# A change to a kernel

A Trainium2 kernel in Tile for eight cores. Each change is traced through the code before it is run; then its result is given, and at the end why.

## The inputs

From the reference program:

~~~python
D_MODEL = 2048
BATCH = 1
SEQ = 256
DEPTH = 1
MEM_LEN = 256
CHUNK = 64
EPS = 1e-6
GLA_HEADS = 4
GLA_DK = D_MODEL // 16
GLA_DV = D_MODEL // 8
GLA_QK = GLA_HEADS * GLA_DK
GLA_V = GLA_HEADS * GLA_DV
GLA_RANK = 16
GLA_TAU = 16.0
GDN_HEADS = 8
GDN_DK = D_MODEL // 16
GDN_DV = D_MODEL // 16
GDN_QK = GDN_HEADS * GDN_DK
GDN_V = GDN_HEADS * GDN_DV
CONV_W = 4
XA_HEADS = 4
XA_DH = D_MODEL // 8
XA_W = XA_HEADS * XA_DH
N_BRANCH = 3
D_FF = ((8 * D_MODEL // 3 + 255) // 256) * 256
IN_SIZES = (GLA_QK, GLA_QK, GLA_V, GLA_RANK, GLA_V,
            2 * GDN_QK + GDN_V, GDN_HEADS, GDN_HEADS, GDN_V,
            XA_W, N_BRANCH * D_MODEL)
W_IN_COLS = sum(IN_SIZES)
kernel_name = "hybrid_gla_gdn_memxattn_macaron"
~~~

The reference program's inputs, by name, type and shape, before any split over the cores:

~~~text
x: bfloat16 [1, 256, 2048]
mem: bfloat16 [1, 256, 2048]
n_ffn1_pre: bfloat16 [1, 2048]
w_ffn1_gu: bfloat16 [1, 2048, 11264]
w_ffn1_down: bfloat16 [1, 5632, 2048]
n_ffn1_post: bfloat16 [1, 2048]
n_mix_pre: bfloat16 [1, 2048]
w_in: bfloat16 [1, 2048, 14368]
gla_w_lr2: bfloat16 [1, 16, 512]
gla_b_lr: bfloat16 [1, 512]
gla_norm: bfloat16 [1, 256]
gdn_conv: bfloat16 [1, 4, 3072]
gdn_a_log: bfloat16 [1, 8]
gdn_dt_bias: bfloat16 [1, 8]
gdn_norm: bfloat16 [1, 128]
mem_norm: bfloat16 [1, 2048]
w_mem_kv: bfloat16 [1, 2048, 2048]
w_up_gla: bfloat16 [1, 1024, 2048]
w_up_gdn: bfloat16 [1, 1024, 2048]
w_up_xa: bfloat16 [1, 1024, 2048]
w_out: bfloat16 [1, 2048, 2048]
n_mix_post: bfloat16 [1, 2048]
n_ffn2_pre: bfloat16 [1, 2048]
w_ffn2_gu: bfloat16 [1, 2048, 11264]
w_ffn2_down: bfloat16 [1, 5632, 2048]
n_ffn2_post: bfloat16 [1, 2048]
~~~

## The kernel

This version passes the check below.

~~~python
import ml_dtypes
import numpy as np
import concourse.bass as bass
from concourse import mybir
BF = mybir.dt.bfloat16
F32 = mybir.dt.float32
OP = mybir.AluOpType
AF = mybir.ActivationFunctionType
AX = mybir.AxisListType
GROUPS = [list(range(8))]
D = 2048
EPS = 1e-6
FF = 5632
FC = 704
SQ = 128 ** -0.5
BIG = float(2.0 ** 52)
DEPTH = 4
ALL = ("core_a", "core_b", "hbm")
def input_shard_spec():
    return {
        "w_ffn1_down": (None, ALL, None),
        "w_ffn2_down": (None, ALL, None),
        "w_out": (None, ALL, None),
        "w_mem_kv": (None, None, ALL),
        "w_up_gla": (None, None, ALL),
        "w_up_gdn": (None, None, ALL),
        "w_up_xa": (None, None, ALL),
    }
def _constants():
    i = np.arange(128)
    j, f = i[:, None], i[None, :]
    eye = (j == f)
    upper = (j <= f)
    same16 = (j // 16) == (f // 16)
    def off_upper(b):
        return ((j // (2 * b)) == (f // (2 * b))) & ((j // b) % 2 == 0) & ((f // b) % 2 == 1)
    mats = [
        eye,
        upper,
        np.ones((128, 128)),
        -1.0 * (same16 & (j > f)),
        -1.0 * (same16 & (j < f)),
        off_upper(16),
        off_upper(32),
        off_upper(64),
    ]
    return np.concatenate([np.asarray(m, np.float32) for m in mats], axis=1).astype(ml_dtypes.bfloat16)
def kernel(tc, ins, outs):
    nc = tc.nc
    out = outs[0]
    PE, DVE, ACT, POOL, SP = nc.tensor, nc.vector, nc.scalar, nc.gpsimd, nc.sync
    def tt(o, a, b, op, eng=None):
        return (eng or DVE).tensor_tensor(out=o, in0=a, in1=b, op=op)
    def ts(o, a, s1, s2, op0, op1=None, eng=None):
        if op1 is None:
            return (eng or DVE).tensor_scalar(out=o, in0=a, scalar1=s1, scalar2=None, op0=op0)
        return (eng or DVE).tensor_scalar(out=o, in0=a, scalar1=s1, scalar2=s2, op0=op0, op1=op1)
    def stt(o, a, s, b, op0, op1):
        return DVE.scalar_tensor_tensor(out=o, in0=a, scalar=s, in1=b, op0=op0, op1=op1)
    tab = {"load": None, "acts": []}
    def order(after, before):
        tc.add_manual_dep(
            after.ins, before.ins.name,
            mybir.DependencyInfo(mybir.DependencyClass.NoSync, mybir.DependencyReason.SCHED_ONLY),
            reason="table")
    def table(name):
        ld = ACT.preload_act_table_set(name)
        for a in tab["acts"]:
            order(ld, a)
        tab["load"], tab["acts"] = ld, []
    def act(o, a, f, **kw):
        r = ACT.activation(out=o, in_=a, func=f, **kw)
        if f in (AF.Exp, AF.Ln, AF.Silu):
            order(r, tab["load"])
            tab["acts"].append(r)
        return r
    def mm(o, l, r, start=True, stop=True):
        return PE.matmul(o, lhsT=l, rhs=r, start=start, stop=stop)
    def rsqrt(o, a, scale=1.0, tmp=None):
        t = o if tmp is None else tmp
        act(t, a, AF.Ln, scale=scale, bias=epsc[:])
        act(o, t, AF.Exp, scale=-0.5)
    def sigmoid(o, a, shape):
        n = int(np.prod(shape[1:]))
        t = T("sgt", [128, 384], F32)[0:shape[0], 0:n]
        if len(shape) == 3:
            t = t.rearrange("p (a b) -> p a b", a=shape[1])
        ts(t, a, -40.0, None, OP.max)
        act(t, t, AF.Exp, scale=-1.0)
        act(t, t, AF.Ln, bias=1.0)
        act(o, t, AF.Exp, scale=-1.0)
    pools = [
        tc.sbuf_pool(name="sb", bufs=1),
        tc.psum_pool(name="acc", bufs=4),
        tc.psum_pool(name="sm", bufs=4),
    ]
    sb = pools[0].__enter__()
    accp = pools[1].__enter__()
    smp = pools[2].__enter__()
    def T(name, shape, dt=BF, tag=None, **kw):
        return sb.tile(shape, dt, name=name, tag=tag or name, **kw)
    def acc(shape, dt=F32):
        return accp.tile(shape, dt, name="acc", tag="acc")
    def small(shape, dt=F32):
        return smp.tile(shape, dt, name="sm", tag="sm")
    epsc = T("epsc", [128, 1], F32)
    DVE.memset(epsc[:], EPS)
    cp = POOL.partition_id()
    ps_ = SP.partition_id()
    pv = DVE.partition_id()
    wd = []
    def wdma(o, i):
        d = SP.dma_start(out=o, in_=i)
        if len(wd) >= DEPTH:
            tc.add_manual_dep(
                d.ins, wd[-DEPTH].ins.name,
                mybir.DependencyInfo(mybir.DependencyClass.Sync, mybir.DependencyReason.DATA),
                reason="pace")
        wd.append(d)
        return d
    table("natural_log_exp_and_others")
    xt = [T("xt%d" % t, [128, D]) for t in range(2)]
    for t in range(2):
        wdma(xt[t][:], ins["x"][0, t * 128:(t + 1) * 128, :])
    cst = T("cst", [128, 8, 128])
    cdram = nc.inline_tensor(_constants(), name="cmats")
    POOL.dma_start(out=cst[:].rearrange("p a b -> p (a b)"), in_=cdram[:, :])
    vrow = T("vrow", [112, 128])
    for n, k in enumerate(("n_ffn1_pre", "n_ffn1_post", "n_mix_pre", "mem_norm", "n_mix_post", "n_ffn2_pre", "n_ffn2_post")):
        POOL.dma_start(out=vrow[n * 16:(n + 1) * 16, :], in_=ins[k][0, :].rearrange("(r c) -> r c", c=128))
    hg, eh = cp // 2, cp % 2
    v2 = T("v2", [16, 128])
    DVE.memset(v2[:], 0.0)
    for s in range(3):
        POOL.dma_start(out=v2[4 * s:4 * s + 4, :], in_=ins["gdn_conv"][0, :, bass.ds(cp * 128 + s * 1024, 128)])
    POOL.dma_start(out=v2[12:13, :], in_=ins["gla_b_lr"][0:1, bass.ds(hg * 128, 128)])
    POOL.dma_start(out=v2[13:14, :], in_=ins["gla_norm"][0:1, bass.ds(eh * 128, 128)])
    POOL.dma_start(out=v2[14:15, :], in_=ins["gdn_norm"][0:1, :])
    wlr2 = T("wlr2", [16, 128])
    POOL.dma_start(out=wlr2[:], in_=ins["gla_w_lr2"][0, :, bass.ds(hg * 128, 128)])
    gsc = T("gsc", [128, 2])
    POOL.dma_start(out=gsc[:, 0:1], in_=ins["gdn_a_log"][0, bass.ds(cp, 1)].partition_broadcast(128))
    POOL.dma_start(out=gsc[:, 1:2], in_=ins["gdn_dt_bias"][0, bass.ds(cp, 1)].partition_broadcast(128))
    xo = T("xo", [32, D], tag="wup1")
    for h in range(2):
        POOL.dma_start(out=xo[16 * h:16 * h + 16, :], in_=ins["x"][0, bass.ds(cp * 16 + h * 128, 16), :])
    def load_gu(w, name):
        wgu = [T("%s%d" % (name, g), [128, 4, 2, FC], tag="g%d" % g) for g in range(4)]
        for kt in range(16):
            wdma(wgu[kt // 4][:, kt % 4], w[0, kt * 128:(kt + 1) * 128, :].rearrange("p (g c) -> p g c", g=2)[:, :, bass.ds(ps_ * FC, FC)])
        return wgu
    wgu = load_gu(ins["w_ffn1_gu"], "wgu")
    wdn = T("wdn", [128, 6, D], tag="N")
    for k in range(5):
        wdma(wdn[:, k, :], ins["w_ffn1_down"][0, k * 128:(k + 1) * 128, :])
    wdma(wdn[0:64, 5, :], ins["w_ffn1_down"][0, 640:704, :])
    memt = [None, None]
    eye, upper, ones = cst[:, 0, :], cst[:, 1, :], cst[:, 2, :]
    nb16l = cst[:, 3, :]
    mstack = cst[:, 4:8, :]
    f32c = T("f32c", [128, 3, 128], F32)
    DVE.tensor_copy(f32c[:], cst[:, 0:3, :])
    eyef, upperf, onesf = f32c[:, 0, :], f32c[:, 1, :], f32c[:, 2, :]
    onD = T("onD", [128, 3, 128])
    DVE.memset(onD[:, 0, :], 1.0 / D)
    DVE.memset(onD[:, 1, :], 1.0 / 256)
    DVE.memset(onD[:, 2, :], 1.0 / 128)
    pt = small([128, 128], BF)
    PE.transpose(pt[:, 0:112], vrow[:], eye[0:112, 0:112])
    vcol = T("vcol", [128, 112], F32)
    DVE.tensor_copy(vcol[:], pt[:, 0:112])
    pre1, post1, premix, gmem, postmix, pre2, post2 = (vcol[:, 16 * n:16 * n + 16] for n in range(7))
    xw = T("xw", [128, 16, 256], tag="A8")
    def transposed(dst, src, gains):
        for g in range(4):
            p = small([128, 4, 256], BF)
            for d in range(4):
                k = 4 * g + d
                for t in range(2):
                    PE.transpose(p[:, d, t * 128:(t + 1) * 128], src[t][:, k * 128:(k + 1) * 128], eye)
            for d in range(4):
                k = 4 * g + d
                if d % 2 == 0:
                    ts(dst[:, k, :], p[:, d, :], gains[:, k:k + 1], None, OP.mult)
                else:
                    act(dst[:, k, :], p[:, d, :], AF.Copy, scale=gains[:, k:k + 1])
    transposed(xw, xt, pre1)
    def row_stats(src, name):
        col = T(name + "c", [128, 2], F32)
        row = T(name + "r", [128, 256], F32, tag="rowst")
        for t in range(2):
            junk = T("junk", [128, D], BF, tag="wup0")
            act(junk[:], src[t][:], AF.Square, accum_out=col[:, t:t + 1])
        rsqrt(col[:], col[:], scale=1.0 / D)
        p = small([128, 256])
        for t in range(2):
            cb = T("cb", [128, 128], F32, tag="yw", bufs=2)
            ts(cb[:], onesf, col[:, t:t + 1], None, OP.mult)
            mm(p[:, t * 128:(t + 1) * 128], cb[:], eyef)
        DVE.tensor_copy(row[:], p[:])
        return col, row
    _, rB = row_stats(xt, "rx")
    table("silu_and_others")
    ts(post1, post1, 0.5, None, OP.mult)
    ts(post2, post2, 0.5, None, OP.mult)
    p2 = small([128, 128], BF)
    PE.transpose(p2[:, 0:16], v2[:], eye[0:16, 0:16])
    v2c = T("v2c", [128, 16], F32)
    DVE.tensor_copy(v2c[:], p2[:, 0:16])
    blr, glan, gdnn = v2c[:, 12:13], v2c[:, 13:14], v2c[:, 14:15]
    ts(v2c[:, 13:15], v2c[:, 13:15], SQ, None, OP.mult)
    dg = T("dg", [128, 12, 128])
    for n in range(12):
        ts(dg[:, n, :], eye, v2c[:, n:n + 1], None, OP.mult)
    dtc = T("dtc", [128, 1], F32)
    DVE.tensor_copy(dtc[:], gsc[:, 1:2])
    xoT = T("xoT", [128, 16, 32])
    p3 = small([128, 16, 32], BF)
    for k in range(16):
        PE.transpose(p3[:, k, :], xo[:, k * 128:(k + 1) * 128], eye[0:32, 0:32])
    DVE.tensor_copy(xoT[:], p3[:])
    def wg(kt, m, g):
        return wgu[kt // 4][:, kt % 4, g, m * 128:(m + 1) * 128]
    def pack_tail(name):
        wtl = T(name, [128, 16, 2, 64], tag="w_r")
        for g in range(4):
            DVE.tensor_copy(wtl[:, 4 * g:4 * g + 4], wgu[g][:, :, :, 640:704])
        return lambda kt: wtl[:, kt].rearrange("p g c -> p (g c)")
    actT = T("actT", [128, 6, 256])
    def ffn1_gu():
        pairs = [acc([128, 2, 256]) for _ in range(4)] + [small([128, 2, 256])]
        tail = small([128, 256])
        def step(m, kt):
            if m < 5:
                for g in range(2):
                    mm(pairs[m][:, g, :], wg(kt, m, g), xw[:, kt, :],
                       start=kt == 0 and g == 0, stop=kt == 15 and g == 1)
            else:
                mm(tail[:], wtail(kt), xw[:, kt, :], start=kt == 0, stop=kt == 15)
        wtail = pack_tail("wtl")
        for kt in range(12):
            for m in range(5):
                step(m, kt)
        for m in range(6):
            for kt in range(12 if m < 5 else 0, 16):
                step(m, kt)
        for m in range(6):
            gs = T("gs", [128, 256], F32, tag="yw", bufs=2)
            us = T("us", [128, 256], BF, tag="sq", bufs=2)
            if m < 5:
                tt(gs[:], pairs[m][:, 0, :], rB[:], OP.mult)
                act(gs[:], gs[:], AF.Silu)
                tt(us[:], pairs[m][:, 1, :], rB[:], OP.mult)
                tt(actT[:, m, :], gs[:], us[:], OP.mult)
            else:
                tt(gs[:], tail[:], rB[:], OP.mult)
                act(gs[0:64], gs[0:64], AF.Silu)
                tt(actT[0:64, 5, :], gs[0:64], gs[64:128], OP.mult)
    def down(h, wk):
        ps = [acc([128, 4, 128]) for _ in range(4)]
        def step(k, d):
            r = 64 if k == 5 else 128
            mm(ps[d // 4][:, d % 4, :], wk(k)[0:r, d * 128:(d + 1) * 128], actT[0:r, k, h * 128:(h + 1) * 128],
               start=k == 0 and d % 4 == 0, stop=k == 4 and d % 4 == 3)
        for k in (0, 1, 2, 3, 5):
            for d in range(16):
                step(k, d)
        for d in range(16):
            step(4, d)
        return ps
    snd = [T("snd%d" % h, [128, 8, 256]) for h in range(2)]
    rcv = [T("rcv%d" % h, [128, 8, 256]) for h in range(2)]
    def exchange(dst, src, mode, pat, h):
        with tc.collective(replica_groups=GROUPS, shared_outs=[dst], sems=1, stream="s%d" % h) as cc:
            (r,) = cc.sems
            inc = cc.remote_dma_broadcast_einops(dst, src, remote_sem=r, **{mode: pat})
            cc.wait_inc(r, inc, acquire=[dst])
    def scatter(h, ps):
        for b in range(4):
            o = snd[h][:].rearrange("p r (d t) -> p d r t", d=16)[:, 4 * b:4 * b + 4]
            i = ps[b][:].rearrange("p d (r t) -> p d r t", r=8)
            if b % 2 == 0:
                DVE.tensor_copy(o, i)
            else:
                ACT.copy(o, i)
        exchange(rcv[h][:], snd[h][:], "rearrange", "R p S f -> S p R f", h)
    usnd = [T("usnd%d" % h, [128, 256]) for h in range(2)]
    uu = [[T("u%d_%d" % (s, h), [128, 8, 256], tag="u%d" % h) for h in range(2)] for s in range(2)]
    def b16(col):
        return col.unsqueeze(2).broadcast_to([128, 16, 16])
    def rtok(r):
        return r.unsqueeze(1).broadcast_to([128, 16, 16])
    def rms_row(sq, n, mat):
        p = small([128, 16])
        for d in range(16):
            mm(p[:], mat, sq[:, d * 16:(d + 1) * 16], start=d == 0, stop=d == 15)
        r = T("rr", [128, 16], F32, bufs=4)
        rsqrt(r[:], p[:])
        return r
    def post(h, wpost, res, hnew):
        y = small([128, 256])
        for r in range(8):
            mm(y[:], eye, rcv[h][:, r, :], start=r == 0, stop=r == 7)
        sq = T("sq", [128, 256], BF, bufs=2)
        act(sq[:], y[:], AF.Square)
        yw = T("yw", [128, 16, 16], F32, bufs=2)
        tt(yw[:], y[:].rearrange("p (d t) -> p d t", d=16), b16(wpost), OP.mult)
        r = rms_row(sq, 16, onD[:, 0, :])
        tt(yw[:], yw[:], rtok(r[:]), OP.mult)
        tt(hnew, yw[:], res, OP.add)
    def prenorm(h, hcur, wpre, dst):
        sq = T("sq2", [128, 16, 16], BF, tag="sq", bufs=2)
        act(sq[:], hcur, AF.Square)
        hw = T("hw", [128, 16, 16], F32, tag="yw", bufs=2)
        tt(hw[:], hcur, b16(wpre), OP.mult)
        r = rms_row(sq[:].rearrange("p d t -> p (d t)"), 16, onD[:, 0, :])
        tt(usnd[h][:].rearrange("p (d t) -> p d t", d=16), hw[:], rtok(r[:]), OP.mult)
        exchange(dst[:], usnd[h][:], "repeat", "R p f -> S p R f", h)
    h1 = [T("h1_%d" % h, [128, 16, 16], F32) for h in range(2)]
    h2 = [T("h2_%d" % h, [128, 16, 16], F32) for h in range(2)]
    ffn1_gu()
    table("natural_log_exp_and_others")
    for h in range(2):
        ps = down(h, lambda k: wdn[:, k, :])
        scatter(h, ps)
    for h in range(2):
        post(h, post1, xoT[:, :, 16 * h:16 * h + 16], h1[h][:])
        prenorm(h, h1[h][:], premix, uu[0][h])
    wmem = T("wmem", [128, 16, 256], tag="M")
    memt = [T("memt%d" % t, [128, D], tag="xt%d" % t) for t in range(2)]
    for t in range(2):
        wdma(memt[t][:], ins["mem"][0, t * 128:(t + 1) * 128, :])
    wdma(wmem[:], ins["w_mem_kv"][0].rearrange("(k p) c -> p k c", p=128))
    memw = T("memw", [128, 16, 256], tag="A8")
    transposed(memw, memt, gmem)
    _, rM = row_stats(memt, "rm")
    kv = T("kv", [128, 2, 256])
    for b in range(2):
        p = acc([128, 256])
        for kt in range(16):
            mm(p[:], wmem[:, kt, b * 128:(b + 1) * 128], memw[:, kt, :], start=kt == 0, stop=kt == 15)
        tt(kv[:, b, :], p[:], rM[:], OP.mult)
    kvall = T("kvall", [128, 8, 512], tag="A8")
    exchange(kvall[:], kv[:].rearrange("p b m -> p (b m)"), "repeat", "R p f -> S p R f", 0)
    mkT = T("mkT", [128, 2, 256])
    mvT = T("mvT", [128, 2, 256])
    DVE.tensor_copy(mkT[:].rearrange("p b m -> p (b m)"), kvall[:, bass.ds(pv // 2, 1), :].rearrange("p a f -> p (a f)"))
    DVE.tensor_copy(mvT[:].rearrange("p b m -> p (b m)"), kvall[:, bass.ds(pv // 2 + 4, 1), :].rearrange("p a f -> p (a f)"))
    mv = T("mv", [128, 2, 256])
    p = small([128, 2, 256], BF)
    for b in range(2):
        for m in range(2):
            PE.transpose(p[:, m, b * 128:(b + 1) * 128], mvT[:, b, m * 128:(m + 1) * 128], eye)
    DVE.tensor_copy(mv[:], p[:])
    win = ins["w_in"][0].rearrange("(k p) c -> p k c", p=128)
    def wcols(t, j, off, n):
        wdma(t[:, j, :, :], win[:, :, bass.ds(off, n)])
        return t[:, j]
    hs = ps_ // 2
    pr = [T("wpr%d" % g, [128, 2, 16, 128], tag="g%d" % g) for g in range(3)]
    w_dk = wcols(pr[0], 0, ps_ * 128 + 4112, 128)
    wsm = T("wsm", [128, 16, 32])
    wdma(wsm[:, :, 0:16], win[:, :, 2048:2064])
    wdma(wsm[:, :, 16:32], win[:, :, 6160:6176])
    w_dq = wcols(pr[0], 1, ps_ * 128 + 3088, 128)
    w_dv = wcols(pr[1], 0, ps_ * 128 + 5136, 128)
    w_lk = wcols(pr[1], 1, hs * 128 + 512, 128)
    w_lq = wcols(pr[2], 0, hs * 128, 128)
    w_lv = wcols(T("w_lv", [128, 1, 16, 256], tag="g3"), 0, hs * 256 + 1024, 256)
    w_xq = wcols(T("w_xq", [128, 1, 16, 256]), 0, hs * 256 + 7200, 256)
    w_z = wcols(pr[2], 1, ps_ * 128 + 6176, 128)
    w_r = wcols(T("w_r", [128, 1, 16, 128]), 0, ps_ * 128 + 2064, 128)
    wgate = T("wgate", [128, 16, 3, 256], tag="N")
    for b in range(3):
        wdma(wgate[:, :, b, :], win[:, :, bass.ds(ps_ * 256 + 8224 + 2048 * b, 256)])
    ea = T("ea", [128, 1], F32)
    act(ea[:], gsc[:, 0:1], AF.Exp)
    xr = T("xr", [128, 3, 3 + 256])
    DVE.memset(xr[:, :, 0:3], 0.0)
    Sg = T("Sg", [128, 256])
    Sd = T("Sd", [128, 128])
    opay = [T("opay%d" % h, [128, 384]) for h in range(2)]
    oall = [T("oall%d" % h, [128, 8, 384], tag="xt%d" % h) for h in range(2)]
    def W(name, shape, dt=F32, bufs=1, tag=None):
        return T(name, shape, dt, bufs=bufs, tag=tag)
    def bh(ap, n):
        return ap.unsqueeze(1).broadcast_to([128, n, ap.shape[1]])
    class Half:
        pass
    def proj(h):
        s = Half()
        u = uu[0][h]
        def ut(kt):
            return u[:].rearrange("p r (d t) -> p r d t", d=16)[:, :, kt, :]
        def feat(w, o, c0=0):
            for kt in range(16):
                mm(o, w[:, kt, c0:c0 + 128], ut(kt), start=kt == 0, stop=kt == 15)
        s.ut, s.feat = ut, feat
        for n, w in ((1, w_dk), (0, w_dq), (2, w_dv)):
            p = acc([128, 128])
            feat(w, p[:])
            ACT.copy(xr[:, n, 3 + h * 128:3 + (h + 1) * 128], p[:])
            if n == 1:
                p = acc([32, 128])
                for kt in range(16):
                    mm(p[:], wsm[:, kt, :], ut(kt), start=kt == 0, stop=kt == 15)
                s.smf = W("smf", [32, 128], F32)
                ACT.copy(s.smf[:], p[:])
                s.lrT = W("lrT", [16, 128], BF, bufs=2)
                DVE.tensor_copy(s.lrT[:], p[0:16, :])
                p = small([128, 32])
                PE.transpose(p[:], s.smf[:], eyef[0:32, 0:32])
                s.smt = W("smt", [128, 32], F32, bufs=2)
                DVE.tensor_copy(s.smt[:], p[:])
        p = acc([128, 2, 128])
        feat(w_lq, p[:, 0, :])
        feat(w_lk, p[:, 1, :])
        s.lqk = W("lqk", [128, 2, 128], BF, bufs=2)
        ACT.copy(s.lqk[:], p[:])
        p = acc([128, 2, 128])
        for b in range(2):
            feat(w_lv, p[:, b, :], 128 * b)
        lvT = W("lvT", [128, 2, 128], BF)
        ACT.copy(lvT[:], p[:])
        p = small([128, 256], BF)
        for b in range(2):
            PE.transpose(p[:, b * 128:(b + 1) * 128], lvT[:, b, :], eye)
        s.lv = W("lv", [128, 256], BF, bufs=2)
        ACT.copy(s.lv[:], p[:])
        us = W("usel", [128, 4, 256], BF)
        DVE.tensor_copy(us[:].rearrange("p r f -> p (r f)"),
                        u[:, bass.ds((pv % 2) * 4, 4), :].rearrange("p r f -> p (r f)"))
        p = acc([128, 2, 64])
        for b in range(2):
            for kt in range(16):
                mm(p[:, b, :], w_xq[:, kt, b * 128:(b + 1) * 128],
                   us[:].rearrange("p r (d t) -> p r d t", d=16)[:, :, kt, :], start=kt == 0, stop=kt == 15)
        s.xq = W("xq", [128, 2, 64], BF, bufs=2)
        ACT.copy(s.xq[:], p[:])
        return s
    def gated(h, s):
        p = acc([128, 2, 128])
        s.feat(w_z, p[:, 0, :])
        s.feat(w_r, p[:, 1, :])
        e = W("zre", [128, 2, 128], BF)
        sigmoid(e[:], p[:], [128, 2, 128])
        s.zz = W("zz", [128, 2, 128], BF, bufs=2)
        stt(s.zz[:, 0, :], p[:, 0, :], gdnn, e[:, 0, :], OP.mult, OP.mult)
        stt(s.zz[:, 1, :], p[:, 1, :], glan, e[:, 1, :], OP.mult, OP.mult)
    def gdn(h, s):
        cps = small([128, 3, 128])
        for n in (1, 0, 2):
            for w in range(4):
                x = xr[:, n, h * 128 + w:h * 128 + w + 128]
                m = dg[:, 4 * n + w, :]
                if n == 2:
                    mm(cps[:, 2, :], x, m, start=w == 0, stop=w == 3)
                else:
                    mm(cps[:, n, :], m, x, start=w == 0, stop=w == 3)
        e = W("ce", [128, 3, 128], BF)
        sigmoid(e[:], cps[:], [128, 3, 128])
        sil = W("sil", [128, 3, 128], BF)
        tt(sil[:], cps[:], e[:], OP.mult)
        sq = W("csq", [128, 2, 128], BF)
        act(sq[:], sil[:, 0:2, :], AF.Square)
        p = small([128, 2, 128])
        mm(p[:], ones, sq[:])
        rs = W("crs", [128, 2, 128], BF)
        rsqrt(rs[:], p[:], tmp=W("rtmp", [128, 256], tag="sgt")[:].rearrange("p (a b) -> p a b", a=2))
        qk = W("qk", [128, 2, 128], BF)
        tt(qk[:], sil[:, 0:2, :], rs[:], OP.mult)
        qT, kT = qk[:, 0, :], qk[:, 1, :]
        ba = W("ba", [128, 2])
        DVE.tensor_copy(ba[:].unsqueeze(2), s.smt[:, 16:32].rearrange("p (b a) -> p b a", b=2)[:, :, bass.ds(pv, 1)])
        bet = W("bet", [128, 1])
        sigmoid(bet[:], ba[:, 0:1], [128, 1])
        l = W("gl1", [128, 1])
        act(l[:], ba[:, 1:2], AF.Abs, bias=dtc[:])
        act(l[:], l[:], AF.Exp, scale=-1.0)
        act(l[:], l[:], AF.Ln, bias=1.0)
        mx = W("gmx", [128, 1])
        ts(mx[:], ba[:, 1:2], dtc[:], 0.0, OP.add, OP.max)
        gn = W("gn", [128, 1])
        stt(gn[:], l[:], mx[:], ea[:], OP.add, OP.mult)
        gb = W("gb", [128, 2, 128])
        act(gb[:, 0, :], onesf, AF.Copy, scale=gn[:])
        act(gb[:, 1, :], onesf, AF.Copy, scale=bet[:])
        pg = small([128, 3, 128])
        mm(pg[:, 0, :], gb[:, 0, :], upperf)
        mm(pg[:, 1, :], gb[:, 1, :], eyef)
        mm(pg[:, 2, 0:1], upperf, gn[:])
        G = W("Gcol", [128, 2])
        DVE.tensor_copy(G[:, 0:1], pg[:, 2, 0:1])
        ts(G[:, 1:2], pg[:, 0, 127:128], -1.0, None, OP.mult)
        X = W("X", [128, 2, 128], BF)
        ts(X[:, 0, :], pg[:, 0, :], G[:, 0:1], 0.0, OP.subtract, OP.max)
        ts(X[:, 1, :], pg[:, 0, :], G[:, 0:1], 0.0, OP.subtract, OP.min)
        act(X[:, 0, :], X[:, 0, :], AF.Exp, scale=-1.0)
        act(X[:, 1, :], X[:, 1, :], AF.Exp)
        tt(X[:, 0, :], X[:, 0, :], upper, OP.mult)
        tt(X[:, 1, :], X[:, 1, :], nb16l, OP.mult)
        pk = small([128, 2, 128])
        mm(pk[:], kT, qk[:])
        at = W("at", [128, 128], BF)
        tt(at[:], pk[:, 0, :], X[:, 0, :], OP.mult)
        ar = W("ar", [128, 128], BF)
        tt(ar[:], pk[:, 1, :], X[:, 0, :], OP.mult)
        tt(ar[:], ar[:], pg[:, 1, :], OP.mult)
        L = W("L", [128, 5, 128], BF)
        stt(L[:, 0, :], pk[:, 1, :], bet[:], X[:, 1, :], OP.mult, OP.mult)
        tt(L[:, 1:5, :], bh(ar[:], 4), mstack, OP.mult)
        TT = W("TT0", [128, 2, 128], BF, bufs=4, tag="TT")
        tt(TT[:], L[:, 0:2, :], bh(eye, 2), OP.add)
        def update(TT, P, n):
            pu = small([128, 2, 128])
            mm(pu[:, 0, :], TT[:, 1, :], P[:, 0, :])
            mm(pu[:, 1, :], P[:, 0, :], TT[:, 1, :])
            T2 = W("TT%d" % n, [128, 2, 128], BF, bufs=4, tag="TT")
            tt(T2[:], TT[:], pu[:], OP.add)
            return T2
        cur = L[:, 0:2, :]
        for n in range(3):
            w = 2 if n < 2 else 1
            pp = small([128, 2, 128])
            mm(pp[:, 0, :], cur[:, 1, :], cur[:, 0, :])
            if n < 2:
                mm(pp[:, 1, :], cur[:, 0, :], cur[:, 1, :])
            P = W("P%d" % n, [128, 2, 128], BF, bufs=2, tag="PP")
            ACT.copy(P[:, 0:w, :], pp[:, 0:w, :])
            TT = update(TT, P, n + 1)
            cur = P
        for n in range(3):
            px = small([128, 128])
            mm(px[:], L[:, 2 + n, :], TT[:, 0, :])
            Xm = W("Xm%d" % n, [128, 128], BF, bufs=2, tag="Xm")
            ACT.copy(Xm[:], px[:])
            pu = small([128, 2, 128])
            if n < 2:
                mm(pu[:, 0, :], TT[:, 1, :], Xm[:])
            mm(pu[:, 1, :], Xm[:], TT[:, 1, :])
            T2 = W("TM%d" % n, [128, 2, 128], BF, bufs=4, tag="TT")
            lo = 0 if n < 2 else 1
            tt(T2[:, lo:2, :], TT[:, lo:2, :], pu[:, lo:2, :], OP.subtract)
            TT = T2
        R = W("R", [128, 128], BF)
        if h == 0:
            act(R[:], sil[:, 2, :], AF.Copy, scale=bet[:])
        else:
            ng = W("ng", [128, 1])
            act(ng[:], G[:, 0:1], AF.Exp, scale=-1.0)
            ts(ng[:], ng[:], -1.0, None, OP.mult)
            pks = small([128, 128])
            mm(pks[:], kT, Sd[:])
            rv = W("rv", [128, 128], BF)
            stt(rv[:], pks[:], ng[:], sil[:, 2, :], OP.mult, OP.add)
            act(R[:], rv[:], AF.Copy, scale=bet[:])
        pvn = small([128, 128])
        mm(pvn[:], TT[:, 1, :], R[:])
        Vn = W("Vn", [128, 128], BF)
        ACT.copy(Vn[:], pvn[:])
        po = small([128, 128])
        mm(po[:], Vn[:], at[:], start=True, stop=h == 0)
        if h == 1:
            eg = W("eg", [128, 128], BF)
            act(eg[:], pg[:, 0, :], AF.Exp, scale=-1.0)
            qe = W("qe", [128, 128], BF)
            tt(qe[:], qT, eg[:], OP.mult)
            mm(po[:], Sd[:], qe[:], start=False, stop=True)
        else:
            dc = W("dc", [128, 1])
            act(dc[:], G[:, 0:1], AF.Exp, bias=G[:, 1:2])
            Vd = W("Vd", [128, 128], BF)
            act(Vd[:], pvn[:], AF.Copy, scale=dc[:])
            pkt = small([128, 128], BF)
            PE.transpose(pkt[:], kT, eye)
            kt_ = W("ktok", [128, 128], BF)
            DVE.tensor_copy(kt_[:], pkt[:])
            pS = small([128, 128])
            mm(pS[:], kt_[:], Vd[:])
            ACT.copy(Sd[:], pS[:])
        osq = W("osq", [128, 128], BF)
        act(osq[:], po[:], AF.Square, scale=SQ)
        pr = small([128, 128])
        mm(pr[:], onD[:, 2, :], osq[:])
        rr = W("orr", [128, 128], BF)
        rsqrt(rr[:], pr[:], tmp=W("rtmp", [128, 256], tag="sgt")[:, 0:128])
        tt(rr[:], rr[:], po[:], OP.mult)
        tt(opay[h][:, 128:256], rr[:], s.zz[:, 0, :], OP.mult)
    def gla(h, s):
        pg = small([128, 128])
        mm(pg[:], wlr2[:], s.lrT[:])
        l = W("ll", [128, 128])
        act(l[:], pg[:], AF.Abs, bias=blr)
        act(l[:], l[:], AF.Exp, scale=-1.0)
        act(l[:], l[:], AF.Ln, bias=1.0)
        mn = W("lmn", [128, 128])
        ts(mn[:], pg[:], blr, 0.0, OP.add, OP.min)
        tt(l[:], l[:], mn[:], OP.subtract)
        P = W("lP", [128, 128])
        DVE.tensor_tensor_scan(out=P[:], data0=onesf, data1=l[:], initial=0.0, op0=OP.mult, op1=OP.add)
        md = W("lmd", [128, 5])
        ts(md[:, 0:4], P[:, 15:128:32], 1.0 / 16, None, OP.mult)
        ts(md[:, 4:5], P[:, 127:128], -1.0 / 16, None, OP.mult)
        nmd = W("lnmd", [128, 4])
        ts(nmd[:], P[:, 15:128:32], -1.0 / 16, None, OP.mult)
        eq = W("leq", [128, 128], BF)
        ek = W("lek", [128, 4, 128], BF)
        for a in range(4):
            act(eq[:, 32 * a:32 * a + 32], P[:, 32 * a:32 * a + 32], AF.Exp, scale=-1.0 / 16, bias=md[:, a:a + 1])
            act(ek[:, a, :], P[:], AF.Exp, scale=1.0 / 16, bias=nmd[:, a:a + 1])
        q, k = s.lqk[:, 0, :], s.lqk[:, 1, :]
        qd = W("lqd", [128, 128], BF)
        stt(qd[:], eq[:], BIG, q, OP.min, OP.mult)
        kd = W("lkd", [128, 4, 128], BF)
        stt(kd[:], ek[:], BIG, bh(k, 4), OP.min, OP.mult)
        pa = small([128, 128])
        for a in range(4):
            mm(pa[:, 32 * a:32 * a + 32], kd[:, a, :], qd[:, 32 * a:32 * a + 32])
        at = W("lat", [128, 128], BF)
        tt(at[:], pa[:], upper, OP.mult)
        po = small([128, 2, 128])
        if h == 1:
            eqi = W("leqi", [128, 128], BF)
            act(eqi[:], P[:], AF.Exp, scale=-1.0 / 16)
            qi = W("lqi", [128, 128], BF)
            tt(qi[:], eqi[:], q, OP.mult)
        for b in range(2):
            mm(po[:, b, :], s.lv[:, b * 128:(b + 1) * 128], at[:], start=True, stop=h == 0)
            if h == 1:
                mm(po[:, b, :], Sg[:, b * 128:(b + 1) * 128], qi[:], start=False, stop=True)
        if h == 0:
            ekl = W("lekl", [128, 128], BF)
            act(ekl[:], P[:], AF.Exp, scale=1.0 / 16, bias=md[:, 4:5])
            kl = W("lkl", [128, 128], BF)
            tt(kl[:], ekl[:], k, OP.mult)
            pk = small([128, 128], BF)
            PE.transpose(pk[:], kl[:], eye)
            klt = W("lklt", [128, 128], BF)
            DVE.tensor_copy(klt[:], pk[:])
            pS = small([128, 256])
            mm(pS[:], klt[:], s.lv[:])
            ACT.copy(Sg[:], pS[:])
        osq = W("losq", [128, 2, 128], BF)
        act(osq[:], po[:], AF.Square, scale=SQ)
        pr = small([128, 128])
        for b in range(2):
            mm(pr[:], onD[:, 1, :], osq[:, b, :], start=b == 0, stop=b == 1)
        rr = W("lrr", [128, 128], BF)
        rsqrt(rr[:], pr[:], tmp=W("rtmp", [128, 256], tag="sgt")[:, 0:128])
        os_ = W("los", [128, 2, 128], BF)
        ACT.copy(os_[:], po[:])
        tt(rr[:], rr[:], os_[:].rearrange("p b t -> p (b t)")[:, bass.ds((pv % 2) * 128, 128)], OP.mult)
        tt(opay[h][:, 0:128], rr[:], s.zz[:, 1, :], OP.mult)
    def xa(h, s):
        pS = small([64, 256])
        for b in range(2):
            mm(pS[:], s.xq[:, b, :], mkT[:, b, :], start=b == 0, stop=b == 1)
        mx = W("xmx", [64, 2])
        DVE.tensor_reduce(out=mx[:, 0:1], in_=pS[:], axis=AX.X, op=OP.max)
        ts(mx[:, 0:1], mx[:, 0:1], -1.0 / 16, None, OP.mult)
        P = W("xP", [64, 256], BF)
        act(P[:], pS[:], AF.Exp, scale=1.0 / 16, bias=mx[:, 0:1], accum_out=mx[:, 1:2])
        ri = W("xri", [64, 1])
        DVE.reciprocal(out=ri[:], in_=mx[:, 1:2])
        Pb = W("xPb", [64, 256], BF)
        act(Pb[:], P[:], AF.Copy, scale=ri[:])
        pt = small([128, 2, 64], BF)
        for m in range(2):
            PE.transpose(pt[:, m, :], Pb[:, m * 128:(m + 1) * 128], eye[0:64, 0:64])
        PT = W("xPT", [128, 2, 64], BF)
        DVE.tensor_copy(PT[:], pt[:])
        po = small([128, 2, 64])
        for b in range(2):
            for m in range(2):
                mm(po[:, b, :], mv[:, m, b * 128:(b + 1) * 128], PT[:, m, :], start=m == 0, stop=m == 1)
        ACT.copy(opay[h][:, 256:384].rearrange("p (b t) -> p b t", b=2), po[:])
    def gates(h, s):
        s.sg = []
        for b in range(3):
            p = acc([128, 2, 128])
            for d in range(2):
                for kt in range(16):
                    mm(p[:, d, :], wgate[:, kt, b, d * 128:(d + 1) * 128], s.ut(kt), start=kt == 0, stop=kt == 15)
            g = W("sg%d" % b, [128, 2, 128], BF, bufs=2)
            sigmoid(g[:], p[:], [128, 2, 128])
            s.sg.append(g)
    hv = []
    for h in range(2):
        s = proj(h)
        hv.append(s)
        gated(h, s)
        xa(h, s)
        gla(h, s)
        gdn(h, s)
        exchange(oall[h][:], opay[h][:], "repeat", "R p f -> S p R f", h)
    for h in range(2):
        gates(h, hv[h])
    wup = []
    for b, (k, tag) in enumerate((("w_up_gla", "wup0"), ("w_up_gdn", "wup1"), ("w_up_xa", "wup2"))):
        t = T("wup%d" % b, [128, 8, 256], tag=tag)
        wdma(t[:], ins[k][0].rearrange("(k p) c -> p k c", p=128))
        wup.append(t)
    wout = T("wout", [128, 2, D], tag="M")
    wdma(wout[:], ins["w_out"][0].rearrange("(k p) c -> p k c", p=128))
    wgu = load_gu(ins["w_ffn2_gu"], "wgv")
    wdn2 = T("wdn2", [128, 6, D], tag="N")
    for k in range(5):
        wdma(wdn2[:, k, :], ins["w_ffn2_down"][0, k * 128:(k + 1) * 128, :])
    wdma(wdn2[0:64, 5, :], ins["w_ffn2_down"][0, 640:704, :])
    def mix(h, s):
        mixT = W("mixT", [128, 2, 128], BF)
        m = []
        for b in (0, 2, 1):
            p = acc([128, 2, 128])
            for d in range(2):
                for k in range(8):
                    if b < 2:
                        r = oall[h][:, k, 128 * b:128 * b + 128]
                    else:
                        r = oall[h][:, 2 * (k // 2):2 * (k // 2) + 2, 256 + 64 * (k % 2):320 + 64 * (k % 2)]
                    mm(p[:, d, :], wup[b][:, k, d * 128:(d + 1) * 128], r, start=k == 0, stop=k == 7)
            t = W("mx%d" % b, [128, 2, 128], BF, tag=("ce", "sil", "lek")[b])
            tt(t[:], p[:], s.sg[b][:], OP.mult)
            m.append(t)
        tt(m[0][:], m[0][:], m[1][:], OP.add)
        tt(mixT[:], m[0][:], m[2][:], OP.add)
        ps = [acc([128, 4, 128]) for _ in range(4)]
        for d in range(16):
            for k in range(2):
                mm(ps[d // 4][:, d % 4, :], wout[:, k, d * 128:(d + 1) * 128], mixT[:, k, :], start=k == 0, stop=k == 1)
        scatter(h, ps)
    for h in range(2):
        mix(h, hv[h])
    for h in range(2):
        post(h, postmix, h1[h][:], h2[h][:])
        prenorm(h, h2[h][:], pre2, uu[1][h])
    wtail = pack_tail("wtl2")
    def ffn2_gu(h):
        u = uu[1][h]
        def ut(kt):
            return u[:].rearrange("p r (d t) -> p r d t", d=16)[:, :, kt, :]
        c = slice(h * 128, (h + 1) * 128)
        for m in range(6):
            p = acc([128, 2, 128])
            gs = T("gs", [128, 256], F32, tag="yw", bufs=2)
            if m < 5:
                for g in range(2):
                    for kt in range(16):
                        mm(p[:, g, :], wg(kt, m, g), ut(kt), start=kt == 0, stop=kt == 15)
                sigmoid(gs[:, 0:128], p[:, 0, :], [128, 128])
                tt(gs[:, 0:128], gs[:, 0:128], p[:, 0, :], OP.mult)
                tt(actT[:, m, c], gs[:, 0:128], p[:, 1, :], OP.mult)
            else:
                for kt in range(16):
                    mm(p[:, 0, :], wtail(kt), ut(kt), start=kt == 0, stop=kt == 15)
                sigmoid(gs[0:64, 0:128], p[0:64, 0, :], [64, 128])
                tt(gs[0:64, 0:128], gs[0:64, 0:128], p[0:64, 0, :], OP.mult)
                tt(actT[0:64, 5, c], gs[0:64, 0:128], p[64:128, 0, :], OP.mult)
    for h in range(2):
        ffn2_gu(h)
    fin = [T("fin%d" % h, [128, 8, 256], tag="u%d" % h) for h in range(2)]
    for h in range(2):
        ps = down(h, lambda k: wdn2[:, k, :])
        scatter(h, ps)
    for h in range(2):
        ho = T("ho", [128, 16, 16], BF, tag="usnd%d" % h)
        post(h, post2, h2[h][:], ho[:])
        p = small([128, 2, 128], BF)
        for g in range(2):
            PE.transpose(p[:, g, :], ho[:, 8 * g:8 * g + 8, :].rearrange("p d t -> p (d t)"), eye)
        fs = T("fs", [128, 256], BF, tag="sq", bufs=2)
        DVE.tensor_copy(fs[:], p[:].rearrange("p g d -> p (g d)"))
        exchange(fin[h][:], fs[:], "repeat", "R p f -> S p R f", h)
        o = out[0, h * 128:(h + 1) * 128, :].rearrange("(r t) (g b i) -> g b t r i", r=8, g=2, b=8)
        i = fin[h][:].rearrange("p r (g i) -> g p r i", g=2)
        for g in range(2):
            for b in range(8):
                (SP if b % 2 == 0 else ACT).dma_start(out=o[g, b], in_=i[g, 16 * b:16 * b + 16])
    for p in reversed(pools):
        p.__exit__(None, None, None)
~~~

## The check

Each version is built for the chip and then run in the instruction-level simulator with its race detector on. The run must end, and the outputs must be finite and agree with the reference within bounds. A version can fail by a data race, a semaphore race, a deadlock, NaN or inf, wrong values, a read of memory that it has not written, or a refusal by the build. The simulator fills memory that was never written with NaN and refuses most reads of bytes that still belong to an earlier tile. Tile gives a tile its slot at its first write; tiles of one tag take their slots in the order in which the code first writes them, while other ready work may be reordered; a deadlock over slots is found when the kernel is built. The race detector takes semaphore waits and drains, with what follows from them, as order. Queue order serves between TensorE's matmuls and transposes, except in the row-tile case below; on another engine it does not order a compute instruction's write after an earlier compute instruction's read, whatever the distance. It also counts as data races, when nothing orders them, two engines on one PSUM bank and 32-partition quadrant, reads included; two matmuls from different row tiles of one tiling mode into one bank and quadrant; and two Pool instructions in which different Q7 cores both read or both write the same 16 partitions, the cores being counted from each operand's start partition. A wait on an engine's compute instruction covers its earlier compute instructions. Most reads of SBUF or PSUM bytes last written under another tensor's name are refused, padding included.

## Change 1, to the kernel above

~~~diff
--- before.py
+++ after.py
@@ -14,7 +14,7 @@
 FC = 704
 SQ = 128 ** -0.5
 BIG = float(2.0 ** 52)
-DEPTH = 4
+DEPTH = 3
 ALL = ("core_a", "core_b", "hbm")
 def input_shard_spec():
     return {
@@ -80,9 +80,9 @@
         t = o if tmp is None else tmp
         act(t, a, AF.Ln, scale=scale, bias=epsc[:])
         act(o, t, AF.Exp, scale=-0.5)
-    def sigmoid(o, a, shape):
+    def sigmoid(o, a, shape, tmp=None):
         n = int(np.prod(shape[1:]))
-        t = T("sgt", [128, 384], F32)[0:shape[0], 0:n]
+        t = (tmp or T)("sgt", [128, 384], F32)[0:shape[0], 0:n]
         if len(shape) == 3:
             t = t.rearrange("p (a b) -> p a b", a=shape[1])
         ts(t, a, -40.0, None, OP.max)
@@ -120,14 +120,16 @@
         return d
     table("natural_log_exp_and_others")
     xt = [T("xt%d" % t, [128, D]) for t in range(2)]
-    for t in range(2):
-        wdma(xt[t][:], ins["x"][0, t * 128:(t + 1) * 128, :])
+    def load_x(c):
+        for t in range(2):
+            wdma(xt[t][:, c * 512:(c + 1) * 512], ins["x"][0, t * 128:(t + 1) * 128, c * 512:(c + 1) * 512])
     cst = T("cst", [128, 8, 128])
     cdram = nc.inline_tensor(_constants(), name="cmats")
-    POOL.dma_start(out=cst[:].rearrange("p a b -> p (a b)"), in_=cdram[:, :])
+    ACT.dma_start(out=cst[:, 0, :], in_=cdram[:, 0:128])
     vrow = T("vrow", [112, 128])
     for n, k in enumerate(("n_ffn1_pre", "n_ffn1_post", "n_mix_pre", "mem_norm", "n_mix_post", "n_ffn2_pre", "n_ffn2_post")):
-        POOL.dma_start(out=vrow[n * 16:(n + 1) * 16, :], in_=ins[k][0, :].rearrange("(r c) -> r c", c=128))
+        ACT.dma_start(out=vrow[n * 16:(n + 1) * 16, :], in_=ins[k][0, :].rearrange("(r c) -> r c", c=128))
+    ACT.dma_start(out=cst[:, 1:8, :].rearrange("p a b -> p (a b)"), in_=cdram[:, 128:1024])
     hg, eh = cp // 2, cp % 2
     v2 = T("v2", [16, 128])
     DVE.memset(v2[:], 0.0)
@@ -144,12 +146,14 @@
     xo = T("xo", [32, D], tag="wup1")
     for h in range(2):
         POOL.dma_start(out=xo[16 * h:16 * h + 16, :], in_=ins["x"][0, bass.ds(cp * 16 + h * 128, 16), :])
-    def load_gu(w, name):
+    def load_gu(w, name, before=None):
         wgu = [T("%s%d" % (name, g), [128, 4, 2, FC], tag="g%d" % g) for g in range(4)]
         for kt in range(16):
+            if before is not None and kt % 2 == 0 and kt < 8:
+                before(kt // 2)
             wdma(wgu[kt // 4][:, kt % 4], w[0, kt * 128:(kt + 1) * 128, :].rearrange("p (g c) -> p g c", g=2)[:, :, bass.ds(ps_ * FC, FC)])
         return wgu
-    wgu = load_gu(ins["w_ffn1_gu"], "wgu")
+    wgu = load_gu(ins["w_ffn1_gu"], "wgu", load_x)
     wdn = T("wdn", [128, 6, D], tag="N")
     for k in range(5):
         wdma(wdn[:, k, :], ins["w_ffn1_down"][0, k * 128:(k + 1) * 128, :])
@@ -330,7 +334,8 @@
     memt = [T("memt%d" % t, [128, D], tag="xt%d" % t) for t in range(2)]
     for t in range(2):
         wdma(memt[t][:], ins["mem"][0, t * 128:(t + 1) * 128, :])
-    wdma(wmem[:], ins["w_mem_kv"][0].rearrange("(k p) c -> p k c", p=128))
+    for k in range(0, 16, 8):
+        wdma(wmem[:, k:k + 8, :], ins["w_mem_kv"][0].rearrange("(k p) c -> p k c", p=128)[:, k:k + 8, :])
     memw = T("memw", [128, 16, 256], tag="A8")
     transposed(memw, memt, gmem)
     _, rM = row_stats(memt, "rm")
@@ -354,7 +359,8 @@
     DVE.tensor_copy(mv[:], p[:])
     win = ins["w_in"][0].rearrange("(k p) c -> p k c", p=128)
     def wcols(t, j, off, n):
-        wdma(t[:, j, :, :], win[:, :, bass.ds(off, n)])
+        for k in range(0, 16, 8):
+            wdma(t[:, j, k:k + 8, :], win[:, k:k + 8, bass.ds(off, n)])
         return t[:, j]
     hs = ps_ // 2
     pr = [T("wpr%d" % g, [128, 2, 16, 128], tag="g%d" % g) for g in range(3)]
@@ -372,7 +378,8 @@
     w_r = wcols(T("w_r", [128, 1, 16, 128]), 0, ps_ * 128 + 2064, 128)
     wgate = T("wgate", [128, 16, 3, 256], tag="N")
     for b in range(3):
-        wdma(wgate[:, :, b, :], win[:, :, bass.ds(ps_ * 256 + 8224 + 2048 * b, 256)])
+        for k in range(0, 16, 8):
+            wdma(wgate[:, k:k + 8, b, :], win[:, k:k + 8, bass.ds(ps_ * 256 + 8224 + 2048 * b, 256)])
     ea = T("ea", [128, 1], F32)
     act(ea[:], gsc[:, 0:1], AF.Exp)
     xr = T("xr", [128, 3, 3 + 256])
@@ -381,8 +388,33 @@
     Sd = T("Sd", [128, 128])
     opay = [T("opay%d" % h, [128, 384]) for h in range(2)]
     oall = [T("oall%d" % h, [128, 8, 384], tag="xt%d" % h) for h in range(2)]
+    scr = [T("scr%d" % n, [128, w], BF, tag=t) for n, (t, w) in enumerate((("A8", 4096), ("snd1", 2048), ("rcv1", 2048)))]
+    free = [[t, 0] for t in scr]
+    rings, where = {}, {"half": 0}
+    class View:
+        def __init__(self, ap):
+            self.ap = ap
+        def __getitem__(self, k):
+            return self.ap if k == slice(None) else self.ap[k]
+    def carve(shape, dt):
+        n = int(np.prod(shape[1:]))
+        words = n * (2 if dt is F32 else 1)
+        f = next(f for f in free if f[1] + words <= f[0].shape[1])
+        ap = f[0][0:shape[0], f[1]:f[1] + words]
+        f[1] += words
+        if dt is F32:
+            ap = ap.bitcast(F32)
+        if len(shape) == 3:
+            ap = ap.rearrange("p (a b) -> p a b", a=shape[1])
+        return View(ap)
     def W(name, shape, dt=F32, bufs=1, tag=None):
-        return T(name, shape, dt, bufs=bufs, tag=tag)
+        if where["half"] == 0:
+            return T(name, shape, dt, bufs=bufs, tag=tag)
+        ring = rings.setdefault(tag or name, [0, []])
+        if len(ring[1]) < bufs:
+            ring[1].append(carve(shape, dt))
+        ring[0] += 1
+        return ring[1][(ring[0] - 1) % bufs]
     def bh(ap, n):
         return ap.unsqueeze(1).broadcast_to([128, n, ap.shape[1]])
     class Half:
@@ -458,7 +490,7 @@
                 else:
                     mm(cps[:, n, :], m, x, start=w == 0, stop=w == 3)
         e = W("ce", [128, 3, 128], BF)
-        sigmoid(e[:], cps[:], [128, 3, 128])
+        sigmoid(e[:], cps[:], [128, 3, 128], W)
         sil = W("sil", [128, 3, 128], BF)
         tt(sil[:], cps[:], e[:], OP.mult)
         sq = W("csq", [128, 2, 128], BF)
@@ -466,14 +498,14 @@
         p = small([128, 2, 128])
         mm(p[:], ones, sq[:])
         rs = W("crs", [128, 2, 128], BF)
-        rsqrt(rs[:], p[:], tmp=W("rtmp", [128, 256], tag="sgt")[:].rearrange("p (a b) -> p a b", a=2))
+        rsqrt(rs[:], p[:], tmp=W("rtmp", [128, 384], tag="sgt")[:, 0:256].rearrange("p (a b) -> p a b", a=2))
         qk = W("qk", [128, 2, 128], BF)
         tt(qk[:], sil[:, 0:2, :], rs[:], OP.mult)
         qT, kT = qk[:, 0, :], qk[:, 1, :]
         ba = W("ba", [128, 2])
         DVE.tensor_copy(ba[:].unsqueeze(2), s.smt[:, 16:32].rearrange("p (b a) -> p b a", b=2)[:, :, bass.ds(pv, 1)])
         bet = W("bet", [128, 1])
-        sigmoid(bet[:], ba[:, 0:1], [128, 1])
+        sigmoid(bet[:], ba[:, 0:1], [128, 1], W)
         l = W("gl1", [128, 1])
         act(l[:], ba[:, 1:2], AF.Abs, bias=dtc[:])
         act(l[:], l[:], AF.Exp, scale=-1.0)
@@ -499,13 +531,17 @@
         act(X[:, 1, :], X[:, 1, :], AF.Exp)
         tt(X[:, 0, :], X[:, 0, :], upper, OP.mult)
         tt(X[:, 1, :], X[:, 1, :], nb16l, OP.mult)
+        Xb = W("Xb", [128, 128], BF)
+        tt(Xb[:], X[:, 0, :], pg[:, 1, :], OP.mult)
+        if h == 1:
+            eg = W("eg", [128, 128], BF)
+            act(eg[:], pg[:, 0, :], AF.Exp, scale=-1.0)
         pk = small([128, 2, 128])
         mm(pk[:], kT, qk[:])
         at = W("at", [128, 128], BF)
         tt(at[:], pk[:, 0, :], X[:, 0, :], OP.mult)
         ar = W("ar", [128, 128], BF)
-        tt(ar[:], pk[:, 1, :], X[:, 0, :], OP.mult)
-        tt(ar[:], ar[:], pg[:, 1, :], OP.mult)
+        tt(ar[:], pk[:, 1, :], Xb[:], OP.mult)
         L = W("L", [128, 5, 128], BF)
         stt(L[:, 0, :], pk[:, 1, :], bet[:], X[:, 1, :], OP.mult, OP.mult)
         tt(L[:, 1:5, :], bh(ar[:], 4), mstack, OP.mult)
@@ -561,8 +597,6 @@
         po = small([128, 128])
         mm(po[:], Vn[:], at[:], start=True, stop=h == 0)
         if h == 1:
-            eg = W("eg", [128, 128], BF)
-            act(eg[:], pg[:, 0, :], AF.Exp, scale=-1.0)
             qe = W("qe", [128, 128], BF)
             tt(qe[:], qT, eg[:], OP.mult)
             mm(po[:], Sd[:], qe[:], start=False, stop=True)
@@ -583,7 +617,7 @@
         pr = small([128, 128])
         mm(pr[:], onD[:, 2, :], osq[:])
         rr = W("orr", [128, 128], BF)
-        rsqrt(rr[:], pr[:], tmp=W("rtmp", [128, 256], tag="sgt")[:, 0:128])
+        rsqrt(rr[:], pr[:], tmp=W("rtmp", [128, 384], tag="sgt")[:, 0:128])
         tt(rr[:], rr[:], po[:], OP.mult)
         tt(opay[h][:, 128:256], rr[:], s.zz[:, 0, :], OP.mult)
     def gla(h, s):
@@ -646,7 +680,7 @@
         for b in range(2):
             mm(pr[:], onD[:, 1, :], osq[:, b, :], start=b == 0, stop=b == 1)
         rr = W("lrr", [128, 128], BF)
-        rsqrt(rr[:], pr[:], tmp=W("rtmp", [128, 256], tag="sgt")[:, 0:128])
+        rsqrt(rr[:], pr[:], tmp=W("rtmp", [128, 384], tag="sgt")[:, 0:128])
         os_ = W("los", [128, 2, 128], BF)
         ACT.copy(os_[:], po[:])
         tt(rr[:], rr[:], os_[:].rearrange("p b t -> p (b t)")[:, bass.ds((pv % 2) * 128, 128)], OP.mult)
@@ -691,7 +725,9 @@
         gated(h, s)
         xa(h, s)
         gla(h, s)
+        where["half"] = h
         gdn(h, s)
+        where["half"] = 0
         exchange(oall[h][:], opay[h][:], "repeat", "R p f -> S p R f", h)
     for h in range(2):
         gates(h, hv[h])
@@ -701,7 +737,8 @@
         wdma(t[:], ins[k][0].rearrange("(k p) c -> p k c", p=128))
         wup.append(t)
     wout = T("wout", [128, 2, D], tag="M")
-    wdma(wout[:], ins["w_out"][0].rearrange("(k p) c -> p k c", p=128))
+    for k in range(2):
+        wdma(wout[:, k, :], ins["w_out"][0, k * 128:(k + 1) * 128, :])
     wgu = load_gu(ins["w_ffn2_gu"], "wgv")
     wdn2 = T("wdn2", [128, 6, D], tag="N")
     for k in range(5):
~~~

### Trace

1. The hunks in order.
   - `DEPTH` 4→3: pacing of the SP loads.
   - `sigmoid(..., tmp=None)`: may take `sgt` from another allocator.
   - `load_x(c)`: `xt` loaded in four 512-column pieces.
   - `cst`/`vrow` loads move from POOL to ACT, with `cst` in two parts.
   - `load_gu(..., before)`: calls `load_x` among the `wgu` loads.
   - `wmem`, `wcols`, `wgate`: each load split into k halves.
   - `scr` tiles under tags `A8`, `snd1`, `rcv1`, with `carve`, `View`, `rings`; `W` branches on `where["half"]`.
   - `gdn`: passes `W` to `sigmoid`, widens `rtmp` to 384, adds `Xb`, moves `eg` up.
   - `gla`: `rtmp` width. Half loop: sets `where["half"]`. `wout`: split by k.

2. Pacing. With 3 entries in `wd`, the fourth load waits on `wd[-3]`, the first. Every wait names an earlier SP DMA, so pacing by itself makes no cycle.

3. `load_x`. Is all of `xt` written before `transposed(xw, xt, pre1)`? `before` runs at kt=0,2,4,6 with c=0,1,2,3, covering columns 0:512, 512:1024, 1024:1536 and 1536:2048 for both t. That is 2048 columns, all traced before the reads. The second `load_gu` passes no `before`, so it does not touch `xt`.

4. ACT loads. `cst[:, 0, :]` takes columns 0:128 and `cst[:, 1:8, :]` takes 128:1024; 128+896=1024. `vrow` takes seven 16-row pieces, 112 rows. These are plain copies without cast, which the Trainium skill's DMA page allows on the ACT queue.

5. Split loads. `range(0, 16, 8)` gives 0:8 and 8:16. For `w_xq` the piece is [128,8,256] on both sides; for `wgate[:, k:k+8, b, :]` it is [128,8,256] too. `wout[:, k, :]` takes rows k*128 to k*128+128, the same layout as `(k p) c`. All close.

6. `Xb`. `tt(Xb[:], X[:, 0, :], pg[:, 1, :], OP.mult)` has one SBUF and one PSUM input, within the single-PSUM-input rule for VectorE. `ar` becomes pk·(X·pg), the same product apart from rounding. `eg` reads `pg[:, 0, :]`, complete by then. Moving it earlier shortens the life of `pg`.

7. `sgt` widths. In half 0, `rtmp` [128,384] sliced 0:256 is the slot size that `sigmoid` already uses. In half 1 the ring `sgt` is created once at 384 F32 by the first `sigmoid`, and every later slice (1, 256, 128) fits it. `View.__getitem__` with a tuple compares unequal to `slice(None)` and indexes the AP. These forms close.

8. Which scratch tile does each half-1 buffer take? `carve` is first fit, counted in bf16 words, and `scr[0]` has 4096. Running totals:
   - `ce` 384; `sgt` 768 → 1152; `sil` → 1536; `csq` → 1792; `crs` → 2048; `qk` → 2304.
   - `ba` → 2308; `bet` → 2310; `gl1` → 2312; `gmx` → 2314; `gn` → 2316.
   - `gb` 2·128 F32 = 512 → 2828; `Gcol` → 2832; `X` → 3088; `Xb` → 3216; `eg` → 3344; `at` → 3472; `ar` → 3600.
   - `L` is 5·128 = 640: 3600+640 = 4240 > 4096, so `L` goes to `scr[1]`, tag `snd1`.
   - `TT0` 256 → 3856 in `scr[0]`. `P0` would reach 4112, so it goes to `scr[1]` at 896; TT1 1152, P1 1408, TT2 1664, TT3 1920.
   - `Xm0` → 3984 in `scr[0]`; `Xm1` → 2048 in `scr[1]`; `R` then goes to `scr[2]`, tag `rcv1`.
   
   The last small buffers fit, so `next` does not run out. All three scratch tiles are written.

9. Is `A8` free for `scr[0]`? The tag's order of first writes is `xw`, `memw`, `kvall`, `scr0`. The last reads of `kvall` are the `mkT` and `mvT` copies, which do not depend on `gdn(1)`. The slot is 4096 words, as `kvall` is. `scr0` can therefore take the slot.

10. Is `snd1` free for `scr[1]`? `snd = [T("snd%d" % h, ...) for h in range(2)]` is created once, with tag `snd1` for h=1 and `bufs=1`. `scatter` always uses that same object: `o = snd[h][:].rearrange(...)` and `exchange(rcv[h][:], snd[h][:], ...)`. It runs for h=1 after `down` in FFN 1, then again in `mix(1, ...)`, and again after FFN 2. A tile is released only when all its accessors are done, so `snd1` keeps its slot through the last `scatter(1, ps)`, far beyond `gdn(1)`. No second `snd1` object is created after `scr1`.

11. The chain, followed round. `stt(L[:, 0, :], ...)` in `gdn(1)` is the first write of `scr1` and waits for the slot of `snd1`. That release needs `scatter(1)` of `mix(1)`. Its input `ps` comes from `mixT`, which multiplies `oall[1]`, filled by `exchange(oall[h][:], opay[h][:], ...)` with h=1. `opay[1][:, 128:256]` is written at the end of `gdn(1)` from `rr`, which descends from `TT` and hence from `L`. So `L` waits for itself. Could other ready work break the loop? No: each link is a data dependency or the release, and the one buffer cannot be given twice.

12. `rcv1` gives the same cycle again: `R` first writes `scr2`, while `rcv[1]` is still to be filled and read by `post(1, postmix, ...)` and by the final `post`, both after `gdn(1)`.

13. Weighing. The DMA hunks, `Xb` and the moved `eg` close. The slot cycle on `snd1` follows from the order of accesses on every schedule and needs no timing; `rcv1` repeats it. It is met while slots are being assigned, before any simulated access could race or read stale bytes. The forecast is a deadlock over slots, found at the build.

Verdict before the run: it deadlocks (chance of passing: 3 in 100).

### Result

The version deadlocked.

~~~text
concourse.bass_interp.DeadlockException: Deadlock detected!
Tile scr1_1055 (needed by I-1911, InstTensorScalarPtr from kernel.py::59) is waiting for a slot of tag 'snd1' of pool 'sb' (bufs=1); all of that tag's slots are held by snd1_299.
Tile scr2_1056 (needed by I-1968, InstTensorTensor from kernel.py::53) is waiting for a slot of tag 'rcv1' of pool 'sb' (bufs=1); all of that tag's slots are held by rcv1_301.
If the tiles on a line above must be live at the same time, raise bufs= for their tag or give some of them another tag.
Core 0, ins I-1913, InstTensorTensor from kernel.py::53 deadlocked waiting for instruction I-1911, InstTensorScalarPtr from kernel.py::59 to complete in instruction I-1913
Core 0, ins I-1913, InstTensorTensor from kernel.py::53 deadlocked waiting for instruction I-1912, InstTensorTensor from kernel.py::53 to complete in instruction I-1913
Core 0, ins I-1915, InstMatmult from kernel.py::78 deadlocked waiting for instruction I-1911, InstTensorScalarPtr from kernel.py::59 to complete in instruction I-1915
Core 0, ins I-1915, InstMatmult from kernel.py::78 deadlocked waiting for instruction I-1912, InstTensorTensor from kernel.py::53 to complete in instruction I-1915
Core 0, ins I-1916, InstMatmult from kernel.py::78 deadlocked waiting for instruction I-1911, InstTensorScalarPtr from kernel.py::59 to complete in instruction I-1916
Core 0, ins I-1916, InstMatmult from kernel.py::78 deadlocked waiting for instruction I-1912, InstTensorTensor from kernel.py::53 to complete in instruction I-1916
Core 0, ins I-1916, InstMatmult from kernel.py::78 deadlocked waiting for instruction I-1915, InstMatmult from kernel.py::78 to start in instruction I-1916
Core 0, ins I-1917, InstTensorCopy from kernel.py::565 deadlocked waiting for instruction I-1916, InstMatmult from kernel.py::78 to complete in instruction I-1917
[cut]
~~~

## Trying a fix

Steps 10 to 12 found this fault. The message's `scr1_1055`, needed by I-1911 at line 59, is step 11's `L` write, and `snd1_299` holds its slot; `scr2_1056`, needed by I-1968, is step 12's `R` write behind `rcv1_301`. The repair tried here is to end both holders' lives before `gdn(1)`.

~~~diff
--- before.py
+++ after.py
@@ -767,4 +767,6 @@
                 mm(ps[d // 4][:, d % 4, :], wout[:, k, d * 128:(d + 1) * 128], mixT[:, k, :], start=k == 0, stop=k == 1)
         scatter(h, ps)
+    snd[1] = T("snd1m", [128, 8, 256], tag="snd1")
+    rcv[1] = T("rcv1m", [128, 8, 256], tag="rcv1")
     for h in range(2):
         mix(h, hv[h])
~~~

The old tiles now end with the first FFN's `scatter(1)` and `post(1)`, so `scr1` and `scr2` get their slots; the new tiles follow the last reads in `gdn(1)`. All are 2048 bf16 words wide, so nothing is added to SBUF. `exchange` already fills tiles in reused slots, such as `fin`. The risk is a fault in the carved views, which the deadlock may have hidden; it does not look likely. Chance of passing: 83 in 100.

The patched version passed the check.

The run confirms that the patch cures the cycle and keeps the scratch; the patched version was not run on a chip. The new tiles must wait for the scratch's last use in `gdn(1)`. No hunk was proven alone. The try's "step 12's `R` write" is false: I-1968 is an `InstTensorTensor` from line 53, a `tt`, while `R` is written by `act`.

## Why change 1 failed

The deciding rule, applied in step 10 and in line with the message: a slot stays held until all accesses of its tile are done, and each of these tags has one slot.

`R`, `rv`, `Vn` and `qe` all fall in `scr[2]`. The `tt` that the message shows waiting there is likely `tt(qe[:], qT, eg[:], OP.mult)`: its inputs `qT` and `eg` are made before `L` and lie in `scr[0]`, so it needs nothing that `L` makes. Its result still feeds `opay[1]`, which closes the second cycle.

The patch cures both cycles by order of ownership: old tile, scratch, new tile. Both added lines are needed. In the passing kernel before the change, `snd1` and `rcv1` each had a single owner, so no tile waited for their slots.

On a chip. The build stops while the instructions are being ordered, so no program exists and nothing reaches a chip.

The trace in hindsight. The forecast was right. Steps 10 and 11 decided it, and the carve totals of step 8 recount correctly: 3600 before `L`, 2048 filled in `scr[1]`.

Step 12 is false in "`R` first writes `scr2`": in code order `stt(rv[:], ...)` writes there before `act(R[:], ...)`, and the message names a `tt`. The `rcv1` cycle that it drew stands.

The failing run settles that both tags are stuck, and does not list `A8` as waiting in the printed part, in line with step 9.

To carry over. When scratch tiles are added under an existing one-slot tag, check whether the old owner's Python object is used again after the scratch's first write, and whether that later use depends on the scratch, through its data or through another wait.
